# A change to a kernel

A Trainium2 kernel in Tile. Each change is traced through the code before it is run; then its result is given, and at the end why.

## The inputs

From the reference program:

~~~python
D_MODEL = 1024
BATCH = 1
SEQ = 256
DEPTH = 2
DN_ALPHA = (2.0 * DEPTH) ** 0.25
DN_BETA = (8.0 * DEPTH) ** -0.25
LN_EPS = 1e-5
NEG_INF = -1e30
D_FF = 256 * ((8 * D_MODEL // 3 + 255) // 256)
MACARON_WEIGHT = 0.5
CONV_CH = D_MODEL
CONV_WIDTH = 31
SSM_D_INNER = D_MODEL
SSM_HEAD_DIM = 64
SSM_HEADS = SSM_D_INNER // SSM_HEAD_DIM
SSM_GROUPS = 4
SSM_HEADS_PER_GROUP = SSM_HEADS // SSM_GROUPS
SSM_STATE = 128
SSM_CONV_WIDTH = 4
SSM_CHUNK = 256
SSM_CONV_DIM = SSM_D_INNER + 2 * SSM_GROUPS * SSM_STATE
NSA_HEAD_DIM = 64
NSA_HEADS = D_MODEL // NSA_HEAD_DIM
NSA_KV_HEADS = 4
NSA_GQA = NSA_HEADS // NSA_KV_HEADS
CMP_LEN = 32
CMP_STRIDE = 16
CMP_HIDDEN = 2 * NSA_HEAD_DIM
SEL_BLOCK = 64
N_SELECT = 16
WINDOW = 512
Q_BLOCK = 64
FORCED_SCORE = 1e4
ROPE_THETA = 10000.0
N_BRANCH = 3
A_IN = 2 * CONV_CH
B_IN = 2 * SSM_D_INNER + 2 * SSM_GROUPS * SSM_STATE + SSM_HEADS
C_IN = NSA_HEADS * NSA_HEAD_DIM + 6 * NSA_KV_HEADS * NSA_HEAD_DIM + 3 * NSA_HEADS
~~~

The reference program's inputs, by name, type and shape:

~~~text
x: float32 [1, 256, 1024]
c: float32 [1, 1024]
ada_w: float32 [2, 1024, 9216]
ada_b: float32 [2, 9216]
ln_g: float32 [2, 3, 1024]
ln_b: float32 [2, 3, 1024]
ffn_w_gate: float32 [2, 2, 1024, 2816]
ffn_w_up: float32 [2, 2, 1024, 2816]
ffn_w_down: float32 [2, 2, 2816, 1024]
w_in: float32 [2, 1024, 10816]
conv_a_w: float32 [2, 31, 1024]
conv_a_b: float32 [2, 1024]
norm_a_g: float32 [2, 1024]
norm_a_b: float32 [2, 1024]
w_a_out: float32 [2, 1024, 1024]
ssm_conv_w: float32 [2, 4, 2048]
ssm_conv_b: float32 [2, 2048]
ssm_dt_bias: float32 [2, 16]
ssm_a_log: float32 [2, 16]
ssm_d: float32 [2, 16]
ssm_norm_w: float32 [2, 1024]
w_b_out: float32 [2, 1024, 1024]
cmp_pe_k: float32 [2, 32, 64]
cmp_pe_v: float32 [2, 32, 64]
cmp_k_w1: float32 [2, 2048, 128]
cmp_k_w2: float32 [2, 128, 64]
cmp_v_w1: float32 [2, 2048, 128]
cmp_v_w2: float32 [2, 128, 64]
w_c_out: float32 [2, 1024, 1024]
w_o: float32 [2, 1024, 1024]
~~~

## The kernel

This version passes the check below. Parts that the changes do not touch are left out, as marked.

~~~python
from contextlib import ExitStack, contextmanager
import re
import numpy as np
import concourse.bass as bass
import concourse.tile as tile
from concourse import mybir
from concourse._compat import with_exitstack
F32 = mybir.dt.float32
F32R = mybir.dt.float32r
BF16 = mybir.dt.bfloat16
AF = mybir.ActivationFunctionType
ALU = mybir.AluOpType
AX = mybir.AxisListType
PSUM = bass.MemoryType.PSUM
P = 128
T = 256
D = 1024
KT = D // P
L = 2
# ... lines 20 to 27 left out
UNIT = 8
SPLIT = 8
GELU_C = 0.7978845608028654
VEC = {}
NVEC = 0
for _n, _w in (("ln_g", 24), ("ln_b", 24), ("conv_a_b", 8), ("norm_a_g", 8), ("norm_a_b", 8),
               ("conv_a_w", 8 * TAPS), ("ssm_conv_w", 16 * STAPS), ("ssm_conv_b", 16), ("ssm_norm_w", 8),
               ("ssm_d", 8), ("dt_bias", 1), ("a_log", 1), ("pe_k", 16), ("pe_v", 16), ("k_w2", 128), ("v_w2", 64)):
    VEC[_n] = (NVEC, _w)
# ... lines 37 to 43 stand in the diff
CSB = {}
NCSB = 0
for _n, _w in (("ident", 128), ("up", 128), ("lo", 384), ("cmp", 256)):
    CSB[_n] = (NCSB, _w)
    NCSB += _w
SETS = {}
for _i, _s in enumerate(((AF.Exp, AF.Tanh), (AF.Silu,), (AF.Sqrt,))):
# ... lines 51 to 56 left out
WAIT = 0.6
# ... lines 58 to 60 left out
    shape = tuple(shape)
    if shape not in _grids:
# ... lines 63 to 66 left out
def regroup(g, pattern, sizes):
    left, right = [re.findall(r"\([^)]*\)|\S+", side) for side in pattern.split("->")]
# ... lines 69 to 78 left out
class Buf:
    def __init__(self, pool, tag, shape, dt, name, psum):
        self.pool, self.tag, self.shape, self.dt, self.name, self.psum = pool, tag, tuple(shape), dt, name, psum
# ... lines 82 to 84 left out
        self.end = 0.0
# ... lines 86 to 90 left out
class View:
# ... lines 92 to 103 left out
    def rearrange(self, pattern, **sizes):
        return self._next(lambda a: a.rearrange(pattern, **sizes), regroup(self.g, pattern, sizes))
    def to_broadcast(self, shape):
        return self._next(lambda a: a.to_broadcast(shape), np.broadcast_to(self.g, shape))
    def bitcast(self, dt):
        return self._next(lambda a: a.bitcast(dt), self.g, dt)
    def window(self, offset, dims):
        shape = [self.shape[0]] + [n for _, n in dims]
        last = offset + sum(s * (n - 1) for s, n in dims)
# ... lines 113 to 134 left out
class Op:
    __slots__ = ("eng", "key", "cost", "fn", "seq", "deps", "users", "wait", "ready", "start", "end", "bufs", "table", "main", "lab")
class Plan:
# ... lines 138 to 141 left out
    def buf(self, pool, tag, shape, dt, name, kind=None, psum=False):
# ... lines 143 to 145 left out
    def rec(self, eng, cost, fn, outs, ins, key, table=None, extra=()):
        o = Op()
        o.eng, o.key, o.cost, o.fn, o.seq, o.table = eng, key, cost, fn, len(self.ops), table
# ... lines 149 to 181 left out
        o.ready = 0.0
# ... lines 183 to 187 left out
    def schedule(self, fifo, caps, kinds):
# ... lines 189 to 206 left out
        while len(out) < len(self.ops):
            best = None
            for e, (t, avail) in engines.items():
# ... lines 210 to 237 left out
                elif pick and e in ("ACT", "DVE"):
                    end = min(pick[0] + WAIT, pick[0] + pick[3].cost)
# ... lines 240 to 250 left out
            s, _, _, o = best
# ... lines 252 to 266 left out
            o.start, o.end = s, s + cost
            eng[0] = o.end
            if o.main:
                pos = max(pos, o.key)
            if o.eng == "DMA":
                o.end += 1.1
            out.append(o)
            for b in o.bufs:
                b.left -= 1
                b.end = max(b.end, o.end + LAT[o.eng])
                if not b.left and b.tag in caps:
                    free[b.tag].append(b.end)
                    if b.kind in kinds:
                        used[b.kind] -= 1
            for u, lat in o.users:
                u.wait -= 1
                u.ready = max(u.ready, o.end + lat)
                if not u.wait:
                    engines[u.eng][1].append(u)
        self.time = max(e[0] for e in engines.values())
        return out
RUSH = 20000
LEAD = 64
CONV = 670
# ... lines 291 to 300 stand in the diff
    TMP = 12
    RAW = 6
    WHI = 4
    WLO = 4
    def __init__(self, ctx, tc, a):
        super().__init__()
# ... lines 307 to 309 left out
        self.pools = {
            "one": pool("one", 1), "raw": pool("raw", self.RAW), "whi": pool("whi", self.WHI), "wlo": pool("wlo", self.WLO),
# ... lines 312 to 315 left out
        self.tile_no = 0
# ... lines 317 to 320 left out
        self.last = []
# ... lines 322 to 325 left out
    def key(self):
        return self.tile_no if self.keyed is None else self.keyed
# ... lines 328 to 332 left out
    def one(self, shape, name, dt=F32, tag=None):
        tag = tag or name
        self.slots[tag] = 1
        return self.buf(self.pools["one"], tag, shape, dt, name)
    def two(self, shape, name, dt=F32):
        self.slots[name] = 2
        return self.buf(self.pools["m2"], name, shape, dt, name)
    def some(self, shape, name, n):
        self.slots[name] = n
        return self.buf(self.pools[f"m{n}"], name, shape, F32, name)
    def big8(self, name, dt=F32, shape=(P, KT, T)):
        return self.buf(self.pools["b8"], "b8", shape, dt, name)
    def mm_bank(self, name="mm"):
        return self.buf(self.pools["mm"], "mm", (P, 512), F32, name, psum=True)
    def x_bank(self, name="x", kind="misc"):
        return self.buf(self.pools["x"], "x", (P, 512), F32, name, kind=kind, psum=True)
    def t256(self, name, dt=F32):
        return self.buf(self.pools["t"], "t", (P, T), dt, name)
# ... lines 351 to 353 left out
    def c(self, name):
        o, w = CST[name]
        return self.cst[:, o:o + w]
# ... lines 357 to 359 left out
    def op(self, eng, cost, fn, outs, ins, key=None, table=None, extra=()):
        return self.rec(eng, cost, fn, outs, ins, self.key() if key is None else key, table, extra)
    def mm(self, out, lhsT, rhs, start, stop, key=None):
        m, n = lhsT.n, rhs.n
        if lhsT.dt == F32:
            cost = max(n, 128 if m > 64 else 64) * 1.667e-3 + 0.005
        elif lhsT.dt == F32R:
            cost = max(n, 256 if m > 64 else 128) / 2400 + 0.0025
        else:
            cost = max(n, 64) / 2400 + 0.0025
        return self.op("PE", cost, lambda: self.nc.tensor.matmul(real(out), lhsT=real(lhsT), rhs=real(rhs),
                                                          start=start, stop=stop), [out], [lhsT, rhs], key)
    def trans(self, out, in_, ident, key=None):
# ... lines 373 to 375 left out
        return sum(0.06 for s in scalars if isinstance(s, View))
    def tt(self, out, a, b, op, key=None):
        self.op("DVE", 0.068 + 1.0417e-3 * out.n,
                lambda: self.nc.vector.tensor_tensor(real(out), real(a), real(b), op), [out], [a, b], key)
    def ts(self, out, a, s1, s2, op0, op1=None, key=None):
        rate = 1.03e-3 if a.buf.psum else 0.523e-3
        def fn():
            if s2 is None:
                self.nc.vector.tensor_scalar(real(out), real(a), real(s1), None, op0)
            else:
                self.nc.vector.tensor_scalar(real(out), real(a), real(s1), real(s2), op0, op1)
        self.op("DVE", 0.068 + rate * out.n + self.ap_cost(s1, s2), fn, [out], [a, s1, s2], key)
    def stt(self, out, a, s, b, op0, op1, key=None, accum_out=None):
# ... lines 389 to 394 left out
    def red(self, out, a, op, key=None):
        self.op("DVE", 0.068 + 1.03e-3 * a.n, lambda: self.nc.vector.tensor_reduce(real(out), real(a), AX.X, op),
                [out], [a], key)
    def recip(self, out, a, key=None):
        self.op("DVE", 0.068 + 6.25e-3 * out.n, lambda: self.nc.vector.reciprocal(real(out), real(a)), [out], [a], key)
    def cp(self, out, a, key=None):
        self.op("DVE", 0.068 + (1.03e-3 if a.buf.psum else 0.523e-3) * out.n,
                lambda: self.nc.vector.tensor_copy(real(out), real(a)), [out], [a], key)
    def act(self, out, a, f, key=None, scale=None, bias=None, accum_out=None, extra=()):
        def fn():
            k = {n: real(x) for n, x in (("scale", scale), ("bias", bias), ("accum_out", accum_out)) if x is not None}
            self.nc.scalar.activation(real(out), real(a), f, **k)
        cost = (0.05 if a.buf.psum else 0.093) + 0.8333e-3 * out.n
        cost += sum(0.093 for x in (scale, bias, accum_out) if isinstance(x, View))
        self.op("ACT", cost, fn, [out, accum_out], [a, scale, bias], key, SETS.get(f), extra)
    def zero(self, out, key=None):
        self.op("POOL", 0.04 + 0.83e-3 * out.n, lambda: self.nc.gpsimd.memset(real(out), 0.0), [out], [], key)
    def fill(self, out, x):
        self.op("DVE", 0.1, lambda: self.nc.vector.memset(real(out), x), [out], [])
    def dma(self, out, src, nbytes, key=None):
# ... lines 415 to 417 left out
    def unit(self, u, native):
        raw = self.buf(self.pools["raw"], "raw", (P, UNIT * P), F32, "raw")
        base = u * UNIT
        src = self.a["ws"][u]
# ... lines 422 to 447 left out
    def triple(self, out, wh, wl, xh, xl, start, stop, key, moving=False):
# ... lines 449 to 461 left out
    def main(self, o):
        o.main = True
        self.last.append(o)
    def pair(self, out, wh, wl, xh, start, moving=False):
# ... lines 466 to 471 left out
        self.main(self.op("PE", 2 * (n / 2400 + 0.0025), fn, [out], [wh, wl, xh], self.tile_no - 1))
    def single(self, out, wh, xl, stop, moving=False):
# ... lines 474 to 478 left out
        self.main(self.op("PE", n / 2400 + 0.0025, fn, [out], [wh, xl], self.tile_no - 1))
    def mm3(self, out, xh, xl, n):
        for k in range(n):
            i = self.tile_no
# ... lines 483 to 489 left out
    def setup(self):
        nc = self.nc
        cb = self.big8("cb", shape=(P, D))
        self.dma(cb, bass.AP(tensor=self.a["c"].tensor, offset=self.a["c"].offset, ap=[[0, P], [1, D]]), P * D * 4, -999)
        self.sc = self.one((P, D), "sc")
        self.act(self.sc, cb, AF.Silu)
        self.adab = self.one((P, L, 72), "adab")
# ... lines 497 to 502 stand in the diff
        for l in range(L):
            self.modbuf[l] = self.one((P, 72), f"modraw{l}")
            self.mod[l] = self.one((P, 72), f"mod{l}")
    def setup_late(self):
        self.cst = self.one((P, NCST), "cst")
        self.dma(self.cst, self.a["cst"], P * NCST * 4, 200)
        self.csb = self.one((P, NCSB), "csb", BF16)
        self.dma(self.csb, self.a["csb"], P * NCSB * 2, 200)
        self.oh = self.one((P, 16), "oh", F32R)
        self.act(self.oh, self.c("onehot"), AF.Copy, key=300)
    def ada_raw(self, l, i, key):
        raw = self.big8("ada", shape=(P, 2, D))
        self.dma(raw, self.a["ada"][l, i], P * 2 * D * 4, key)
        return raw
    def ada(self, l, t0, key, t1=None, raw=None):
        t1 = t0 + 1 if t1 is None else t1
        raw = raw or self.ada_raw(l, t0 // 2, key - 30)
        for j, t in enumerate((t0, t1)):
            s = slice(t, t + 1)
            self.stt(raw[:, j], raw[:, j], 1.0, self.sc, ALU.mult, ALU.mult, key=key, accum_out=self.modbuf[l][:, s])
            self.tt(self.mod[l][:, s], self.modbuf[l][:, s], self.adab[:, l, s], ALU.add, key=key)
    def modcol(self, l, sub, which):
        o = sub * 24 + which * 8
        return self.mod[l][:, o:o + 8]
    def prep_in(self, l, sub, g, b):
        new = lambda n: self.one((P, 8), n, tag=f"{n}{sub % 2}")
        A, B, ag, ab = new("A"), new("B"), new("ag"), new("ab")
        self.ts(A, self.modcol(l, sub, 1), 1.0, None, ALU.add)
        self.tt(B, A, b, ALU.mult)
        self.tt(B, B, self.modcol(l, sub, 0), ALU.add)
        self.tt(A, A, g, ALU.mult)
        self.ts(ag, g, ALPHA, None, ALU.mult)
        self.ts(ab, b, ALPHA, None, ALU.mult)
        return A, B, ag, ab
    def u_alloc(self):
        self.uh = self.big8("uh", F32R)
        self.ul = self.big8("ul", F32R)
        self.ha = self.big8("ha")
    def u_tile(self, k, xk, A, B):
        u = self.t256("u")
        self.act(self.uh[:, k], xk, AF.Identity, bias=B, scale=A)
        self.act(u, xk, AF.Identity, bias=B, scale=A)
        self.tt(self.ul[:, k], u, self.uh[:, k], ALU.subtract)
    def rstd(self, var, tag="rs"):
        sd = self.t256("sd")
        self.act(sd, var, AF.Sqrt, bias=self.eps)
        rs = self.one((P, T), tag)
        self.recip(rs, sd)
        return rs
# ... lines 552 to 562 stand in the diff
        self.vb = self.x_bank("vb", None)
    def res_add(self, d, y, gc):
        if not self.end:
            return self.res_part(d, y, gc)
        r = self.r
        add = lambda o, a, b: self.tt(o, a, b, ALU.add)
        def square(k):
            sq = self.t256("sq")
            self.act(sq, r[:, k], AF.Square)
            return sq
        with self.at(self.tile_no - RUSH if d == KT - 1 else None):
            if d > 3:
                self.tt(self.ha[:, d], self.ha[:, d], self.shift, ALU.subtract, key=self.tile_no - 30)
            self.stt(r[:, d], y, gc[:, d:d + 1], self.ha[:, d], ALU.mult, ALU.add)
            if d == 1:
                self.sum = self.t256("sum")
                add(self.sum, r[:, 0], r[:, 1])
            elif d == 2:
                add(self.sum, self.sum, r[:, 2])
            elif d == 3:
                add(self.sum, self.sum, r[:, 3])
                self.mm(self.st[:, :T], self.ones, self.sum, True, True)
                self.shift = self.one((P, T), "shift")
                self.ts(self.shift, self.st[:, :T], 2.0, None, ALU.mult)
                for k in range(4):
                    self.tt(r[:, k], r[:, k], self.shift, ALU.subtract)
                sq = [square(k) for k in range(4)]
                add(sq[0], sq[0], sq[1])
                add(sq[2], sq[2], sq[3])
                add(sq[0], sq[0], sq[2])
                self.mm(self.vb[:, :T], self.ones, sq[0], True, False)
            elif d == 4:
                self.sq = square(d)
            elif 4 < d < KT - 1:
                sq = square(d)
                add(self.sq, self.sq, sq)
                if d == 5:
                    self.sum = self.t256("sum")
                    add(self.sum, r[:, 4], r[:, 5])
                else:
                    add(self.sum, self.sum, r[:, 6])
                    self.mm(self.mb[:, :T], self.ones, self.sum, True, False)
                    self.mm(self.vb[:, :T], self.ones, self.sq, False, False)
            elif d == KT - 1:
# ... lines 607 to 644 stand in the diff
            with self.at(base + CHAIN[2] + CHAIN[3] * k):
                self.tt(r[:, k], r[:, k], self.rs, ALU.mult)
# ... lines 647 to 653 stand in the diff
            for b in banks:
                i = self.tile_no
                self.main(self.mm(b, self.wt(native=True), self.p[:, k], k == 0, k == KT - 1, key=i))
        return [self.fix(b) for b in banks]
    def fix(self, b):
        col = self.some((P, 2), "col", 8)
        self.cp(col, b[:, T:])
        t = self.t256("fix")
        self.stt(t, self.mean, col[:, 0:1], b[:, :T], ALU.mult, ALU.add)
        self.tt(t, t, self.rs, ALU.mult)
        return t, col[:, 1:2]
    def res_end(self, l, sub):
        if not self.end:
            return self.norm()
        r, mean = self.r, self.mb[:, :T]
        g = self.v("ln_g")[:, sub * 8:sub * 8 + 8]
        b = self.v("ln_b")[:, sub * 8:sub * 8 + 8]
        with self.at(self.tile_no - RUSH):
            self.act(self.warm, self.eps, AF.Sqrt, extra=[self.last[-4]])
            v = self.t256("v")
            self.act(v, mean, AF.Square)
            self.tt(v, self.vb[:, :T], v, ALU.subtract)
            rs = self.rstd(v)
        for k in range(KT):
            s = slice(k, k + 1)
            with self.at(self.tile_no - RUSH + 1 + k):
                self.tt(r[:, k], r[:, k], mean, ALU.subtract)
                self.tt(r[:, k], r[:, k], rs, ALU.mult)
                self.act(r[:, k], r[:, k], AF.Identity, bias=b[:, s], scale=g[:, s])
                self.dma(self.a["out"][:, k], r[:, k], P * T * 4)
    def prep_next(self, l, sub):
        if l == L - 1 and sub == 2:
            return
        g = self.v("ln_g")[:, sub * 8:sub * 8 + 8]
        b = self.v("ln_b")[:, sub * 8:sub * 8 + 8]
        nl, ns = (l, sub + 1) if sub < 2 else (l + 1, 0)
        self.A, self.B, self.ag, self.ab = self.prep_in(nl, ns, g, b)
    def hidden(self, f, g, u, gb=None, ub=None):
        sg = self.t256("sg")
        self.act(sg, g, AF.Silu, bias=gb)
        h = self.t256("h")
# ... lines 695 to 705 left out
    def ffn_up(self, nf, ready=None):
# ... lines 707 to 720 left out
        for k in range(KT):
# ... lines 722 to 727 left out
            if k == KT - 3:
                self.act(self.warm, self.eps, AF.Silu, extra=[self.last[-1]], key=self.tile_no - RUSH)
# ... lines 730 to 733 left out
    def ffn(self, l, sub, ada, ready=None):
        base = self.tile_no
        ada = list(ada)
        first = ADA0 if ready else ADA
        step = (2 * NF * KT + 4 * NF + 24 - first) / max(len(ada), 1)
        ada = [(base + first + i * step, x) for i, x in enumerate(ada)]
        def side():
            while ada and ada[0][0] - 30 <= self.tile_no:
                k, (al, t) = ada.pop(0)
                self.ada(al, t, k)
        nf = FIRST[2 * l + sub // 2]
        self.ffn_up(nf, ready)
        side()
        for f in range(nf, NF):
            m = self.mm_bank()
            self.proj(m[:, :T])
            self.proj(m[:, T:])
            self.hidden(f, m[:, :T], m[:, T:])
            side()
        gc = self.one((P, 8), "gc")
        for d in range(KT):
            m = self.mm_bank()
            self.mm3(m[:, :T], lambda f: self.hh[f // 8][:, f % 8], lambda f: self.hl[f // 8][:, f % 8], NF)
            if d == 0:
                self.res_begin(l, sub)
                self.ts(gc, self.modcol(l, sub, 2), 0.5, None, ALU.mult)
            self.res_add(d, m[:, :T], gc)
            side()
        while ada:
            k, (al, t) = ada.pop(0)
            self.ada(al, t, k)
        self.res_end(l, sub)
    def mixer(self, l, ada=()):
        z = self.early(4)
        self.mix_v()
        self.mix_small()
        self.mix_a(z)
        self.mix_c(l)
        self.gates("g2")
        self.mix_x()
# ... lines 774 to 786 stand in the diff
        self.V = self.one((P, 2, 512), "V")
        b = [self.x_bank(f"v{i}", None) for i in range(2)]
        late = []
        for k in range(KT):
            wh, wl = self.wt(4)
            for t in range(2):
# ... lines 793 to 800 left out
        for t in range(2):
            self.act(self.V[:, t], b[t], AF.Copy)
    def mix_small(self):
        one = self.one
        m = self.mm_bank()
        self.proj(m[:, :T])
        sm = self.t256("sm")
        self.act(sm, m[:, :T], AF.Identity, bias=self.v("dt_bias"))
        na = one((P, 1), "na")[0:16]
        self.act(na, self.v("a_log")[0:16], AF.Exp)
        self.ts(na, na, -1.0, None, ALU.mult)
        tb = self.x_bank("smt")
        for t in range(2):
            self.trans(tb[:, t * P:t * P + P], sm[:, t * P:t * P + P], self.c("ident"))
        tv = tb[:, :T].rearrange("p (t c) -> p t c", t=2)
        self.smt = smt = one((P, 2, 80), "smt")
        gate, dt, x = smt[:, :, 0:48], smt[:, :, 64:80], tv[:, :, 64:80]
        self.act(gate, tv[:, :, 0:48], AF.Tanh, scale=0.5)
        new = lambda n: one((P, 32), n).rearrange("p (t c) -> p t c", t=2)
        e, s_, p = new("spe"), new("sps"), new("spp")
        self.act(e, x, AF.Abs)
        self.act(e, e, AF.Exp, scale=-1.0)
        self.ts(dt, x, 0.0, None, ALU.max)
        self.ts(gate, gate, 0.5, 0.5, ALU.mult, ALU.add)
        self.ts(s_, e, 2.0, None, ALU.add)
# ... lines 826 to 828 left out
        self.ts(p, e, 1.0 / 15, None, ALU.mult)
# ... lines 830 to 833 left out
        self.gcm = one((P, 2, 16), "gcm")
        self.cp(self.gcm, gate.rearrange("p t (h b) -> p t h b", b=3)[:, :, :, 0])
        self.ts(self.gcm[:, 0], self.gcm[:, 0], self.c("late"), None, ALU.mult)
        with self.at(self.tile_no + 60):
            tri = self.c("tri")
            ab = self.x_bank("acs")
            self.mm(ab[0:16, :T], smt[:, 0, 64:80], tri, True, False)
            self.mm(ab[0:16, P:T], smt[:, 1, 64:80], tri[:, :P], False, True)
            acs = self.t256("acs")[0:16]
            self.ts(acs, ab[0:16, :T], na, None, ALU.mult)
            self.acr = acr = one((P, 384), "acr", F32R)
            self.zero(acr.bitcast(F32))
            for o, i in ((slice(0, T), slice(0, T)), (slice(T, 384), slice(P, T))):
                self.act(acr[0:16, o], acs[:, i], AF.Copy)
                self.tt(acr[32:48, o], acs[:, i], acr[0:16, o], ALU.subtract)
            nb = self.x_bank("nac")
            for t in range(2):
# ... lines 851 to 870 stand in the diff
        self.zero(S[64:, :1024].rearrange("p (g t) -> p g t", g=4)[:, :, T - 1:T])
        Sg = S[:, :1024].rearrange("p (i g t) -> p i g t", i=2, g=2)
        mv = m.rearrange("p (i t) -> p i t", i=2)
        for g in range(2):
            r = slice(g * 64, g * 64 + 64)
            self.act(Sg[0:64, :, g, :], mv[r], AF.Copy)
            self.cp(Sg[64:, :, g, 0:T - 1], mv[r, :, 1:])
        X = self.big8("X", shape=(P, 64, 16))
        pe = self.v("pe_v" if which else "pe_k")[:, None, :].to_broadcast([P, 64, 16])
        self.tt(X, S.window(0, [(16, 64), (2, 16)]), pe, ALU.add)
        return X
    def compress(self, X, w1):
        hb = self.x_bank("hid")
        for j in range(16):
            self.several(0.25, [(hb[w * 64:w * 64 + 64, :P], X[w][:, :, j], w1[w][:, j], j == 0, j == 15)
                                for w in range(2)])
        h = self.t256("gh")[:, :P]
        self.act(h, hb[:, :P], AF.Copy)
        t = self.t256("gt")[:, :P]
        self.tt(t, h, h, ALU.mult)
        self.ts(t, t, 0.044715, 1.0, ALU.mult, ALU.add)
        self.tt(t, t, h, ALU.mult)
        self.act(t, t, AF.Tanh, scale=GELU_C)
        self.stt(h, t, 1.0, h, ALU.add, ALU.mult)
        tb = self.x_bank("gT")
        self.trans(tb[:, :P], h, self.c("ident"))
        at = self.one((P, P), "at")
        self.ts(at, tb[:, :P], 0.5, None, ALU.mult)
# ... lines 899 to 905 stand in the diff
            for par in range(2):
                r = slice(par * 64, par * 64 + 64)
                dst = self.kcz[r, hf].window(16 * par, [(320, 2), (160, 2), (1, 16)])
                src = krc[r, 32 * hf:32 * hf + 32].rearrange("p (g n) -> p g n", g=2)[:, :, None, :]
                self.cp(dst, src.to_broadcast([64, 2, 2, 16]))
        self.vz = []
        for hf in range(2):
            ex = self.t256("ex")[:, :P]
            self.cp(ex.rearrange("p (g r n) -> p g r n", g=2, r=4),
                    at[:, 64 + 32 * hf:96 + 32 * hf].rearrange("p (g n) -> p g n", g=2)[:, :, None, :]
                    .to_broadcast([P, 2, 4, 16]))
            vb = self.x_bank("vcmp")
            self.mm(vb[:, :64], ex, self.v("v_w2"), True, True)
            vz = self.one((P, 8, 64), f"vz{hf}")
            self.tt(vz, vb[:, None, :64].to_broadcast([P, 8, 64]),
                    self.c("bmask")[:, :, None].to_broadcast([P, 8, 64]), ALU.mult)
            self.vz.append(vz)
    def mix_c(self, l):
        w1 = []
        for w in range(2):
            t = self.big8("w1", shape=(P, 16, P))
            self.dma(t, self.a["w1"][l, w], P * 16 * P * 4, key=self.tile_no - 30)
            w1.append(t)
        X = []
        for w in range(2):
            m = self.mm_bank("kc")
            self.proj(m[:, :T])
            self.proj(m[:, T:])
            X.append(self.windows(m, w))
        self.compress(X, w1)
        self.kd = self.big8("kd", shape=(P, 2, 2, 512))
        for kind in range(2):
            m = self.mm_bank("kk")
# ... lines 939 to 947 stand in the diff
        for i in range(0, KT, 2):
# ... lines 949 to 956 stand in the diff
        self.pct = []
        with self.at(pos):
            for hf in range(2):
                self.pct.append(self.attend_cmp(hf))
        steps = [(2 * i + e, t) for i in range(HEADS // 2) for t in range(2) for e in range(2)]
        self.pts = [None, None]
        span = self.tile_no - 16 - pos
        for i, (h, t) in enumerate(steps):
            with self.at(pos + 4 + i * span / len(steps)):
                self.attend_step(h, t)
    def attend_cmp(self, hf):
        two = self.two
        ident = self.c("ident")
        sb = self.x_bank("cs")
        for j in range(4):
            self.mm(sb[:, :T], self.kcz[:, hf, j * P:j * P + P], self.q[:, 4 * hf + j], j == 0, False)
        self.mm(sb[:, :T], self.cb("ident"), self.cb("cmp"), False, True)
        st = self.t256("st")
        self.act(st, sb[:, :T], AF.Copy)
        tb = self.x_bank("ct")
        for t in range(2):
            self.trans(tb[:, t * P:t * P + P], st[:, t * P:t * P + P], ident)
# ... lines 979 to 981 left out
        e = self.t256("ce")
        ev = e.rearrange("p (a n) -> p a n", n=16)
        self.tt(ev, tv, mx[:, :, None].to_broadcast([P, 16, 16]), ALU.subtract)
        self.act(e, e, AF.Exp, scale=0.125)
# ... lines 986 to 990 left out
        self.tt(ev, ev, sm[:, :, None].to_broadcast([P, 16, 16]), ALU.mult)
        pb = self.x_bank("cp")
        for t in range(2):
            self.trans(pb[:, t * P:t * P + P], e[:, t * P:t * P + P], ident)
        pct = self.one((P, T), f"pct{hf}")
        self.act(pct, pb[:, :T], AF.Copy)
        return pct
    def attend_step(self, h, t):
        two = self.two
        gates = self.smt[:, :, 0:48].rearrange("p t (h b) -> p t h b", b=3)
        idb, up, ident = self.cb("ident"), self.cb("up"), self.c("ident")
        g = h // 4
        rows = slice(h % 2 * 64, h % 2 * 64 + 64)
        kd = self.kd[rows, h // 8, (g + h) % 2]
# ... lines 1005 to 1028 left out
        pt = self.some((P, 512), "pt", 3)
# ... lines 1030 to 1045 left out
        if t:
            i = h // 2
            if 0 in NATIVE:
                self.oh_, self.ol_ = self.q, None
                self.act(self.q[:, i], self.ob[:, :T], AF.Copy)
                return
            if i == 0:
                self.oh_, self.ol_ = self.big8("oh", F32R), self.big8("ol", F32R)
            self.act(self.oh_[:, i], self.ob[:, :T], AF.Copy)
            self.tt(self.ol_[:, i], self.ob[:, :T], self.oh_[:, i], ALU.subtract)
    def mix_a(self, z):
        one = self.one
        self.ca = ca = self.big8("ca")
        cw = self.v("conv_a_w").rearrange("p (a b) -> p a b", b=TAPS)
        cbias = one((P, 8), "cbias")
        self.ts(cbias, self.v("conv_a_b"), 2.0, None, ALU.mult)
        end = self.tile_no + CONV
        for i in range(KT):
            ap = one((P, TAPS - 1 + T), f"ap{i}")
            self.zero(ap[:, :TAPS - 1])
            if i < 2:
                (y, yb), (g, gb) = z[2 * i:2 * i + 2]
                self.ts(gb, gb, 0.5, None, ALU.mult)
                self.ts(y, y, yb, None, ALU.add)
# ... lines 1070 to 1074 left out
            th = self.t256("th")
            self.act(th, g, AF.Tanh, scale=0.5, bias=gb)
            self.stt(ap[:, TAPS - 1:], th, 1.0, y, ALU.add, ALU.mult)
            k0 = self.tile_no
            lo = k0 + 8
            lo = self.convk = max(lo, getattr(self, "convk", 0)) if i else lo
            hi = lo + (end - lo) / (KT - i)
            self.convk = hi
            acc = [ca[:, i], self.t256("acc2")]
            self.act(acc[0], ap[:, :T], AF.Identity, bias=cbias[:, i:i + 1], scale=cw[:, i, 0:1], key=lo)
            self.act(acc[1], ap[:, 1:1 + T], AF.Copy, scale=cw[:, i, 1:2], key=lo)
            for j in range(2, TAPS):
                a = acc[j % 2]
                self.stt(a, ap[:, j:j + T], cw[:, i, j:j + 1], a, ALU.mult, ALU.add,
                         key=lo + (hi - lo) * j / TAPS)
            self.tt(acc[0], acc[0], acc[1], ALU.add, key=hi)
            self.act(acc[0], acc[0], AF.Copy, scale=0.5, key=hi)
    def conv_end(self):
        r = self.ca
# ... lines 1094 to 1112 stand in the diff
        for k in range(KT):
            x = r[:, k]
            t = self.t256("th")
            with self.at(pos - TAIL[3] + TAIL[4] * k):
                self.tt(x, x, rs, ALU.mult)
                self.act(x, x, AF.Identity, bias=gb[:, 8 + k:9 + k], scale=gb[:, k:k + 1])
# ... lines 1119 to 1123 left out
                self.act(hi[:, k], x, AF.Copy)
                self.tt(lo[:, k], x, hi[:, k], ALU.subtract)
        return hi, lo
    def mix_x(self):
        one = self.one
        sw = one((P, 16, STAPS), "sw")
        self.ts(sw.rearrange("p a b -> p (a b)"), self.v("ssm_conv_w"), 0.5, None, ALU.mult)
        sb = one((P, 16), "sbias")
        self.ts(sb, self.v("ssm_conv_b"), 0.5, None, ALU.mult)
        self.xs = self.big8("xs")
        self.xdt = self.big8("xdt", shape=(P, 2, D))
        bc = self.big8("bc")
        self.cbt = [None] * 4
        for i in range(16):
# ... lines 1138 to 1143 left out
            self.act(xp[:, STAPS - 1:], m[:, i % 2 * T:i % 2 * T + T], AF.Copy)
            acc = self.t256("acc")
            self.act(acc, xp[:, :T], AF.Identity, bias=sb[:, i:i + 1], scale=sw[:, i, 0:1])
            for j in range(1, STAPS):
                self.stt(acc, xp[:, j:j + T], sw[:, i, j:j + 1], acc, ALU.mult, ALU.add)
            th = self.t256("th")
            self.act(th, acc, AF.Tanh)
            o = self.xs[:, i] if i < 8 else bc[:, i - 8]
            self.stt(o, th, 1.0, acc, ALU.add, ALU.mult)
            if i < 8:
                tb = self.x_bank("xt")
                for t in range(2):
                    self.trans(tb[:, t * P:t * P + P], o[:, t * P:t * P + P], self.c("ident"))
# ... lines 1157 to 1160 left out
            elif i >= 12:
# ... lines 1162 to 1165 left out
                t = one((P, 384), f"cbt{g}")
                self.act(t, cb[:, :384], AF.Copy)
                self.cbt[g] = t
    def mix_z(self):
        self.zs = self.big8("zs")
        for i in range(0, KT, 2):
# ... lines 1172 to 1174 left out
            for j in range(2):
                zz = self.t256("zz")
                self.act(zz, m[:, j * T:j * T + T], AF.Copy, scale=0.5)
                th = self.t256("th")
                self.act(th, zz, AF.Tanh)
                self.stt(self.zs[:, i + j], th, 1.0, zz, ALU.add, ALU.mult)
    def ssd(self):
        ms = self.x_bank("ms", "tb")
        nw = self.v("ssm_norm_w")
        lo = self.cb("lo")
        idb = self.cb("ident")
        span = self.tile_no - 16 - self.ssd0
        exs = [None, None]
        for h in range(HEADS):
            with self.at(self.ssd0 + h * span / HEADS):
                i = h // 2
                eb = self.x_bank("eb", "sb")
                self.mm(eb[:, :384], self.oh[:, h:h + 1].to_broadcast([P, P]), self.acr, True, False)
                self.mm(eb[:, :P], idb, lo[:, :P], False, False)
                self.mm(eb[:, T:384], idb, lo[:, :P], False, True)
                ex = self.some((P, 512), "pt", 3)[:, :384]
                self.act(ex[:, :T], eb[:, :T], AF.Exp, bias=self.nac[:, h:h + 1])
                self.act(ex[:, T:], eb[:, T:384], AF.Exp, bias=self.nac[:, 16 + h:17 + h])
# ... lines 1198 to 1201 left out
                yb = self.x_bank("yb", "ob")
                rows = [slice(0, 64), slice(64, P)]
                col = lambda e: slice((h - 1 + e) * 64, (h + e) * 64)
                self.several(0.76, [(yb[rows[e], :T], self.xdt[:, 0, col(e)], exs[e][:, :T], True, False)
                                    for e in range(2)] +
                             [(yb[rows[e], P:T], self.xdt[:, 1, col(e)], exs[e][:, T:], False, True) for e in range(2)])
# ... lines 1208 to 1217 stand in the diff
            return self.xs, None, rs
        hi = self.big8("ybh", F32R)
        low = self.big8("ybl", F32R)
        for i in range(KT):
            x = self.xs[:, i]
            self.act(hi[:, i], x, AF.Copy, scale=nw[:, i:i + 1])
            self.stt(low[:, i], x, nw[:, i:i + 1], hi[:, i], ALU.mult, ALU.subtract)
        return hi, low, rs
    def gates(self, name):
        g = self.big8(name)
        setattr(self, name, g)
        for i in range(0, KT, 2):
# ... lines 1230 to 1232 left out
            self.act(g[:, i:i + 2], m.rearrange("p (a b) -> p a b", a=2), AF.Tanh, scale=0.5)
    def merge(self, step, yh, yl, rs=None, th=None):
        gates = getattr(self, th)
        if step == 0:
            self.mg = self.big8("mg")
        if step == 2:
            self.mgh, self.mgl = self.mg, None
            if 3 not in NATIVE:
                self.mgh = self.big8("mgh", F32R)
                self.mgl = self.big8("mgl", F32R)
        for d in range(0, KT, 2):
# ... lines 1244 to 1246 left out
            for j in range(2):
# ... lines 1248 to 1254 left out
                if rs is not None:
                    self.tt(t, t, rs, ALU.mult)
                self.tt(g, g, t, ALU.add)
                if step == 2 and 3 in NATIVE:
                    self.act(g, g, AF.Copy, scale=0.5)
                elif step == 2:
                    self.act(self.mgh[:, d + j], g, AF.Copy, scale=0.5)
                    self.stt(self.mgl[:, d + j], g, 0.5, self.mgh[:, d + j], ALU.mult, ALU.subtract)
# ... lines 1263 to 1270 left out
    def start(self):
        self.setup()
        self.x = self.big8("x")
        A = self.one((P, 8), "A", tag="A0")
        self.u_alloc()
        raws = []
        def raw(k):
            n = 2 * FIRST[0] * k - LEAD - FRONT
            raws.append(self.ada_raw(0, k, n))
            self.dma(self.x[:, k], self.a["x"][:, k], P * T * 4, n + 1)
        for k in range(NRAW):
            raw(k)
        def ready(k):
            if k + NRAW < KT:
                raw(k + NRAW)
            self.ada(0, 8 + k, -100 + k, k, raws[k])
            self.ts(A[:, k:k + 1], self.mod[0][:, 8 + k:9 + k], 1.0, None, ALU.add, key=-100 + k)
            with self.at(-100 + k):
                self.u_tile(k, self.x[:, k], A[:, k:k + 1], self.mod[0][:, k:k + 1])
            if k == KT - 1:
                for d in range(KT):
                    self.act(self.ha[:, d], self.x[:, d], AF.Copy, scale=ALPHA, key=200)
        return ready
    def load_vec(self, l):
        self.vec = self.one((P, NVEC), "vec")
        self.dma(self.vec, self.a["vec"][l], P * NVEC * 4, self.tile_no + 100)
    def run(self):
# ... lines 1298 to 1306 stand in the diff
        self.mixer(1)
        self.ffn(1, 2, pairs(1, 64, 72))
@with_exitstack
def tile_net(ctx: ExitStack, tc: tile.TileContext, aps):
    net = Net(ctx, tc, aps)
    net.run()
    net.emit()
def _consts():
    c = {}
# ... lines 1316 to 1324 stand in the diff
    sgn = np.where(i % 64 < 32, -1.0, 1.0)[:, None]
    for pos, a, b in ((np.arange(T), "cos", "sin"), (np.tile(np.arange(16) * 16 + 31, 4), "ccos", "csin")):
        ang = (pos.astype(f32)[None, :] * inv[i % 32][:, None]).astype(f32)
        c[a] = np.cos(ang.astype(np.float64))
        c[b] = np.sin(ang.astype(np.float64)) * sgn
    c["bmask"] = (i[:, None] // 16 == np.arange(8)[None, :])
# ... lines 1331 to 1334 left out
    b["ident"] = np.eye(P)
    up = np.where(i[None, :] > i[:, None], NEG, 0.0)
    z = np.zeros((P, P))
# ... lines 1338 to 1352 left out
def _pack(inp):
    inp = {k: np.asarray(v) for k, v in inp.items()}
    tiles, vecs, w1 = [], [], []
    for l in range(L):
        def ffn(i):
            g = _blocks(inp["ffn_w_gate"][l, i])
            u = _blocks(inp["ffn_w_up"][l, i])
            gu = np.stack([g, u], 1)
            n = FIRST[2 * l + i]
            tiles.append(gu[:n].reshape(2 * n, KT, P, P).transpose(1, 0, 2, 3).reshape(-1, P, P))
            tiles.append(gu[n:].reshape(-1, P, P))
            tiles.append(_blocks(inp["ffn_w_down"][l, i]).reshape(-1, P, P))
        ffn(0)
        w = inp["w_in"][l]
        aa = np.stack([_blocks(w[:, 0:1024]), _blocks(w[:, 1024:2048])], 1)
        tiles.append(aa[:2].reshape(4, KT, P, P).transpose(1, 0, 2, 3).reshape(-1, P, P))
# ... lines 1369 to 1410 left out
        vecs.append(np.concatenate([v[n] for n in VEC], 1))
        w1.append(np.stack([inp[n][l].reshape(16, P, P).transpose(1, 0, 2) for n in ("cmp_k_w1", "cmp_v_w1")]))
    ws = np.concatenate(tiles, 0)
    ws = ws.reshape(-1, UNIT, P, P).transpose(0, 2, 1, 3).reshape(-1, P, UNIT * P)
    ada = inp["ada_w"].transpose(0, 2, 1).reshape(L, 72, P, D)
    order = [t for k in range(8) for t in (8 + k, k)] + list(range(16, 72))
    ada = np.stack([ada[0][order]] + [ada[l] for l in range(1, L)])
    ada = ada.reshape(L, 36, 2, P, D).transpose(0, 1, 3, 2, 4)
# ... lines 1419 to 1444 left out
~~~

## The check

Each version is built for the chip and then run in the instruction-level simulator with its race detector on. The run must end, and the outputs must be finite and agree with the reference within bounds. A version can fail by a data race, a semaphore race, a deadlock, NaN or inf, wrong values, a read of memory that it has not written, or a refusal by the build. The simulator fills memory that was never written with NaN and refuses most reads of bytes that still belong to an earlier tile. Tile gives a tile its slot at its first write; tiles of one tag take their slots in the order in which the code first writes them, while other ready work may be reordered; a deadlock over slots is found when the kernel is built.

## Change 1, to the kernel above

~~~diff
--- before.py
+++ after.py
@@ -37,7 +37,7 @@
     NVEC += _w
 CST = {}
 NCST = 0
-for _n, _w in (("ident", 128), ("perm", 128), ("tri", 256), ("cos", 256), ("sin", 256), ("ccos", 64), ("csin", 64),
+for _n, _w in (("ident", 128), ("tri", 256), ("cos", 256), ("sin", 256), ("ccos", 64), ("csin", 64),
                ("bmask", 8), ("late", 1), ("onehot", 16)):
     CST[_n] = (NCST, _w)
     NCST += _w
@@ -291,10 +291,14 @@
 FIRST = (8, 2, 2, 2)
 CHAIN = (-8, 0, 16, 2)
 ADA = 80
+HA = 80
+SPLITA = 48
+STEP0 = 24
+COUNT = (2, 2, 2, 2, 0)
 NATIVE = (0,)
 TAIL = (60, 2, 44, 36, 4)
 FRONT = 6
-NRAW = 3
+NRAW = 2
 ADA0 = 150
 class Net(Plan):
     BIG = 10
@@ -497,6 +501,8 @@
         self.dma(self.adab, self.a["adab"], P * L * 72 * 4, -LEAD - 4)
         self.ones = self.one((P, P), "ones")
         self.fill(self.ones, 1.0 / D)
+        self.mean32 = self.one((P, P), "mean32")
+        self.fill(self.mean32, 1.0 / 32)
         self.eps = self.one((P, 1), "eps")
         self.fill(self.eps, EPS)
         self.warm = self.one((P, 1), "warm")
@@ -552,11 +558,7 @@
     def res_begin(self, l, sub):
         self.r = self.big8("r")
         self.end = l == L - 1 and sub == 2
-        if not self.end:
-            self.prep_next(l, sub)
-            self.p = self.big8("p", shape=(P, KT, T + 2))
-            self.ts(self.p[:, :, T], self.A, -1.0, None, ALU.mult)
-            self.cp(self.p[:, :, T + 1], self.B)
+        self.at_sub = l, sub
         if self.end:
             self.st = self.x_bank("st", None)
         self.mb = self.x_bank("mb", None)
@@ -607,38 +609,37 @@
                 sq = square(d)
                 self.mm(self.mb[:, :T], self.ones, r[:, d], False, True)
                 self.mm(self.vb[:, :T], self.ones, sq, False, True)
+    def part_begin(self):
+        self.prep_next(*self.at_sub)
+        self.p = self.big8("p", shape=(P, KT, T + 2))
+        self.ts(self.p[:, :, T], self.A, -1.0, None, ALU.mult)
+        self.cp(self.p[:, :, T + 1], self.B)
     def res_part(self, d, y, gc):
         r = self.r
-        add = lambda o, a, b: self.tt(o, a, b, ALU.add)
         with self.at(self.tile_no + CHAIN[0] if d == KT - 1 else None):
             self.stt(r[:, d], y, gc[:, d:d + 1], self.ha[:, d], ALU.mult, ALU.add)
-            self.act(self.p[:, d, :T], r[:, d], AF.Copy, scale=self.A[:, d:d + 1])
-            if d == KT - 1:
-                self.mm(self.mb[:, :T], self.ones, r[:, d], False, True)
-            elif d in (1, 5):
-                self.sum = self.t256("sum")
-                add(self.sum, r[:, d - 1], r[:, d])
-            elif d in (2, 3, 6):
-                add(self.sum, self.sum, r[:, d])
-            if d in (3, 6):
-                self.mm(self.mb[:, :T], self.ones, self.sum, d == 3, False)
+            if d == 3:
+                self.part_begin()
+            for k in range(0 if d == 3 else d, d + 1 if d > 2 else 0):
+                self.act(self.p[:, k, :T], r[:, k], AF.Copy, scale=self.A[:, k:k + 1])
+            if d % 4 == 3:
+                self.partial(self.mb, [r[:, k] for k in range(d - 3, d + 1)], d > 3)
     def norm(self):
         base, r = self.tile_no, self.r
         with self.at(base + CHAIN[0]):
             self.act(self.warm, self.eps, AF.Sqrt, extra=[self.last[-4]])
             mean = self.mean = self.t256("mean")
-            self.act(mean, self.mb[:, :T], AF.Copy)
+            self.act(mean, self.combine(self.mb), AF.Copy)
         sq = {}
         for k in range(KT):
             with self.at(base + CHAIN[1] + k):
                 self.tt(r[:, k], r[:, k], mean, ALU.subtract)
                 sq[k] = self.t256("sq")
                 self.act(sq[k], r[:, k], AF.Square)
-                if k % 2:
-                    self.tt(sq[k], sq[k], sq[k - 1], ALU.add)
-                    self.mm(self.vb[:, :T], self.ones, sq[k], k == 1, k == KT - 1)
+                if k % 4 == 3:
+                    self.partial(self.vb, [sq[i] for i in range(k - 3, k + 1)], k > 3)
         with self.at(base + CHAIN[1] + KT):
-            self.rs = self.rstd(self.vb[:, :T])
+            self.rs = self.rstd(self.combine(self.vb))
             self.u_alloc()
         for k in range(KT):
             s = slice(k, k + 1)
@@ -647,7 +648,7 @@
                 self.u_tile(k, r[:, k], self.A[:, s], self.B[:, s])
         for k in range(KT):
             s = slice(k, k + 1)
-            self.act(self.ha[:, k], r[:, k], AF.Identity, bias=self.ab[:, s], scale=self.ag[:, s], key=base + 40)
+            self.act(self.ha[:, k], r[:, k], AF.Identity, bias=self.ab[:, s], scale=self.ag[:, s], key=base + HA)
     def early(self, n):
         banks = [self.x_bank(f"a{i}", None)[:, :T + 2] for i in range(n)]
         for k in range(KT):
@@ -774,13 +775,20 @@
         self.attend()
         self.merge(0, self.oh_, self.ol_, th="g2")
         self.ssd0 = self.tile_no
+        ada = list(ada)
+        def side(i):
+            for j in range(COUNT[i] if ada else 0):
+                self.ada(*ada.pop(0), self.tile_no + 8 + STEP0 * j)
+        side(0)
         self.mix_z()
+        side(1)
         self.gates("g1")
+        side(2)
         self.merge(1, *self.ssd(), th="g1")
+        side(3)
         self.gates("g0")
         y = self.conv_end()
-        for i, (al, t) in enumerate(ada):
-            self.ada(al, t, self.tile_no + 16 + 16 * i)
+        side(4)
         self.merge(2, *y, th="g0")
         self.mix_out(l)
     def mix_v(self):
@@ -851,20 +859,30 @@
                 self.trans(nb[:, t * 16:t * 16 + 16], acs[:, t * P:t * P + P], self.c("ident")[0:16, 0:16])
             self.nac = one((P, 32), "nac")
             self.ts(self.nac, nb[:, :32], -1.0, None, ALU.mult)
-    def rope(self, src, n, cos, sin, out):
-        xs = self.t256("xs")[:, :n]
-        self.act(xs, src, AF.Copy)
-        rot = self.x_bank("rot")
-        self.mm(rot[:, :n], self.c("perm"), xs, True, True)
-        t2 = self.t256("t2")[:, :n]
-        self.tt(t2, rot[:, :n], sin, ALU.mult)
-        self.tt(xs, xs, cos, ALU.mult)
-        self.tt(out, xs, t2, ALU.add)
+    def rope(self, src, cos, sin, out):
+        shape = src.shape
+        rot = self.some((P, 512), "pt", 3)[:, :src.n]
+        rot = rot if len(shape) < 3 else rot.rearrange("p (a b) -> p a b", a=shape[1])
+        for b in range(4):
+            self.act(rot[b * 32:b * 32 + 32], src[(b ^ 1) * 32:(b ^ 1) * 32 + 32], AF.Copy)
+        if len(shape) == 3:
+            cos, sin = (c[:, None, :].to_broadcast(shape) for c in (cos, sin))
+        self.tt(rot, rot, sin, ALU.mult)
+        self.tt(out, src, cos, ALU.mult)
+        self.tt(out, out, rot, ALU.add)
     def several(self, cost, calls):
         def fn():
             for out, lhsT, rhs, start, stop in calls:
                 self.nc.tensor.matmul(real(out), lhsT=real(lhsT), rhs=real(rhs), start=start, stop=stop)
         self.op("PE", cost, fn, [c[0] for c in calls], [x for c in calls for x in c[1:3]])
+    def partial(self, bank, tiles, last):
+        self.several(0.51, [(bank[g * 32:g * 32 + 32, T:], self.ones[:, :32], x, not last, last)
+                            for g, x in enumerate(tiles)])
+    def combine(self, bank):
+        t = self.t256("cmb")
+        self.act(t, bank[:, T:], AF.Copy)
+        self.mm(bank[:, :T], self.mean32, t, True, True)
+        return bank[:, :T]
     def windows(self, m, which):
         S = self.big8("S", shape=(P, 1040))
         self.zero(S[:, 1024:])
@@ -899,7 +917,7 @@
         kb = self.x_bank("kcmp")
         self.mm(kb[:, :64], self.v("k_w2"), at[:, :64], True, True)
         krc = self.t256("krc")[:, :64]
-        self.rope(kb[:, :64], 64, self.c("ccos"), self.c("csin"), krc)
+        self.rope(kb[:, :64], self.c("ccos"), self.c("csin"), krc)
         self.kcz = self.big8("kcz", shape=(P, 2, 512))
         self.zero(self.kcz)
         for hf in range(2):
@@ -939,9 +957,9 @@
             s = slice(kind * T, kind * T + T)
             for i in range(2):
                 self.proj(m[:, i * T:i * T + T])
+            self.rope(m.rearrange("p (a b) -> p a b", a=2), self.c("cos"), self.c("sin"), self.kd[:, :, 0, s])
             for i in range(2):
                 kd = self.kd[:, i]
-                self.rope(m[:, i * T:i * T + T], T, self.c("cos"), self.c("sin"), kd[:, 0, s])
                 self.act(kd[64:, 1, s], kd[0:64, 0, s], AF.Copy)
                 self.act(kd[0:64, 1, s], kd[64:, 0, s], AF.Copy)
         self.q = self.big8("q")
@@ -949,8 +967,7 @@
             m = self.mm_bank("q")
             for j in range(2):
                 self.proj(m[:, j * T:j * T + T])
-            for j in range(2):
-                self.rope(m[:, j * T:j * T + T], T, self.c("cos"), self.c("sin"), self.q[:, i + j])
+            self.rope(m.rearrange("p (a b) -> p a b", a=2), self.c("cos"), self.c("sin"), self.q[:, i:i + 2])
         self.attn0 = self.tile_no
     def attend(self):
         pos = self.attn0
@@ -1094,19 +1111,23 @@
         pos = self.tile_no
         with self.at(max(self.convk + 1, pos - TAIL[0] - 2)):
             st = self.x_bank("st")
-            self.several(3.44, [(st[:, :T], self.ones, r[:, d], d == 0, d == KT - 1) for d in range(KT)])
+            for d in (0, 4):
+                self.partial(st, [r[:, d + g] for g in range(4)], d > 0)
+            mean = self.combine(st)
             gb = self.one((P, 16), "gb")
             self.ts(gb[:, 0:8], self.v("norm_a_g"), 0.5, None, ALU.mult)
             self.ts(gb[:, 8:16], self.v("norm_a_b"), 0.5, None, ALU.mult)
         var = self.x_bank("var")
+        sq = []
         for e in range(KT):
             with self.at(pos - TAIL[0] + TAIL[1] * e):
-                self.tt(r[:, e], r[:, e], st[:, :T], ALU.subtract)
-                s = self.t256("sq")
-                self.act(s, r[:, e], AF.Square)
-                self.mm(var[:, :T], self.ones, s, e == 0, e == KT - 1)
+                self.tt(r[:, e], r[:, e], mean, ALU.subtract)
+                sq.append(self.t256("sq"))
+                self.act(sq[e], r[:, e], AF.Square)
+                if e % 4 == 3:
+                    self.partial(var, sq[e - 3:], e > 3)
         with self.at(pos - TAIL[2]):
-            rs = self.rstd(var[:, :T])
+            rs = self.rstd(self.combine(var))
         if 2 not in NATIVE:
             hi = self.big8("yah", F32R)
             lo = self.big8("yal", F32R)
@@ -1208,10 +1229,12 @@
                 x = self.xs[:, i]
                 self.stt(x, x, self.v("ssm_d")[:, i:i + 1], yb[:, :T], ALU.mult, ALU.add)
                 self.tt(x, x, self.zs[:, i], ALU.mult)
-                sq = self.t256("sq")
-                self.act(sq, x, AF.Square)
-                self.mm(ms[:, :T], self.ones, sq, i == 0, i == KT - 1)
-        rs = self.rstd(ms[:, :T], "shift")
+                if i % 4 == 3:
+                    sq = [self.t256("sq") for _ in range(4)]
+                    for g in range(4):
+                        self.act(sq[g], self.xs[:, i - 3 + g], AF.Square)
+                    self.partial(ms, sq, i > 3)
+        rs = self.rstd(self.combine(ms), "shift")
         if 1 in NATIVE:
             for i in range(KT):
                 self.act(self.xs[:, i], self.xs[:, i], AF.Copy, scale=nw[:, i:i + 1])
@@ -1298,9 +1321,9 @@
         ready = self.start()
         self.load_vec(0)
         pairs = lambda l, a, b: [(l, t) for t in range(a, b, 2)]
-        self.ffn(0, 0, pairs(0, 16, 56), ready)
+        self.ffn(0, 0, pairs(0, 16, SPLITA), ready)
         self.setup_late()
-        self.mixer(0, pairs(0, 56, 64))
+        self.mixer(0, pairs(0, SPLITA, 64))
         self.ffn(0, 2, pairs(0, 64, 72) + pairs(1, 0, 32))
         self.load_vec(1)
         self.ffn(1, 0, pairs(1, 32, 64))
@@ -1316,9 +1339,6 @@
     i = np.arange(P)
     f32 = np.float32
     c["ident"] = np.eye(P)
-    pm = np.zeros((P, P))
-    pm[(i // 64) * 64 + (i % 64 + 32) % 64, i] = 1
-    c["perm"] = pm
     tri = (i[:, None] <= i[None, :]).astype(f32)
     c["tri"] = np.concatenate([tri, np.ones((P, P))], 1)
     inv = (f32(10000.0) ** (-np.arange(32, dtype=f32) / f32(32))).astype(f32)
~~~

### Trace

1. The hunks in order.
 - `CST` loses "perm" (128 columns), and `_consts` loses `pm`.
 - New constants: `HA`, `SPLITA` = 48, `STEP0`, `COUNT`; `NRAW` goes from 3 to 2.
 - New tile `mean32`, (128,128), filled with 1/32.
 - `res_begin` hands `prep_next` and `p` to `part_begin`, called at d == 3.
 - `res_part`, `norm`, `conv_end` and `ssd` swap full sums for `partial` and `combine` on banks `mb`, `vb`, `st`, `var`, `ms`.
 - The `ha` key moves to base + 80.
 - `mixer` spreads its `ada` calls with `side(i)`.
 - `rope` uses a "pt" tile and four ACT copies in place of the permutation matmul; its callers pass 3-D views.
 - `run` splits the `ada` pairs at 48.

2. Removed names. `self.c("perm")` was read in the old `rope`, which is replaced; no other printed line reads it. SBUF: "perm" gives back 512 bytes per partition and `mean32` takes 512. "pt" keeps its shape (P, 512) and its 3 slots.

3. `partial` algebra. For g = 0..3 the output is `bank[g*32:g*32+32, T:]`, with `self.ones[:, :32]` (128 by 32, value 1/1024) and x (128 by 256). Each of the 32 rows of group g receives the column sum of x_g over 1024. The second call adds four more tiles. `combine` copies 128 by 256 to `t` and multiplies by `mean32`: 128 rows times 1/32 counts each group's sum once. The result is the sum over 8 tiles divided by 1024, equal to the old mean.

4. Flags. Do four `start=True` matmuls in one bank clear each other? The Trainium skill's PSUM page puts the clear at bank × 32-partition quadrant, and the four outputs are in four different quadrants. The second call has `start=not last` = False and finds the bits of columns 256..511 set. Does a start come between? `combine`'s `True, True` into `bank[:, :T]` comes after `act(t, bank[:, T:])`, and it needs `t`, so the partials are read before. Clearing bits leaves data anyway.

5. Output start partitions are 0, 32, 64, 96. The Trainium skill's tensor-engine page gives column tile positions 0/32/64/96, taken from the output's start partition; K = 128 stays one row tile, so the row-tile collision does not apply. Whether the builder adds a narrower check for 96 is not on the page; this remains a residual risk.

6. Reads of unwritten PSUM. `combine` reads all 128 partitions of columns 256..511; four groups of 32 by 256 cover exactly that. `bank[:, :T]` is written by `mm` before `norm` copies it or `rstd` reads it. The `end` branch still uses `self.ones` on `mb[:, :T]` and never `combine`.

7. `res_part`, d = 0, 1, 2: the range is (d, 0), empty, so only `r[:, d]` is written. d = 3: `part_begin` writes `A`, `B`, `p[:, :, T]` and `p[:, :, T+1]`; then k = 0..3 copies, and a partial over r 0..3 with `last` False. d = 4, 5, 6: one copy each. d = 7: copy, and a partial over r 4..7 with `last` True. All eight `p` slabs are written before `early` reads `self.p[:, k]`.

8. `prep_next` needs modulation columns already recorded. D_FF = 2816 gives NF = 22; up takes 352 tiles, down 22 per d. For `ffn(0,0)`: 16 pairs, step (464−150)/16 = 19.6. Columns 24..39 end at pair 11, key 366, recorded once tile_no ≥ 336, before d = 0. `gc` needs 16..23, pairs 0..3. The last pair, key 444, is recorded by the tail loop at worst. Columns 40..47 therefore exist for the mixer's own gate.

9. Mixer 0: `pairs(0, 48, 64)` is 8 pairs and `COUNT` sums to 8, so all of 48..63 is recorded by `side(3)`, ahead of `mix_out` and `prep_next(0, 1)`. Columns 64..71 and layer 1's 0..31 come in `ffn(0,2)`: the needed 0..15 end at pair 11, key 80+11·19.2 = 291. `ffn(1,0)` brings 32..63; columns 32..39 are its first four pairs. With `ada=()` the list is empty and `COUNT[i] if ada else 0` pops nothing.

10. `NRAW` = 2: two raws before; `ready(k)` records raw(k+2) for k ≤ 5, so `raws[k]` and `self.x[:, k]` exist at every k, up to raw 7 at k = 5.

11. `rope`. Block b takes block b^1: 0↔1, 2↔3, which is the old permutation (i%64+32)%64. The copies cover 128 partitions of `rot[:, :src.n]` before the multiply reads it. For `m.rearrange(...)` the shape is (128, 2, 256), and `rot` becomes (128, 2, 256). The `cos`, `sin` broadcasts match. `tt(out, src, cos)` has one PSUM input; the other two have none. All inputs start at partition 0, so no quadrant mismatch. Outputs `self.kd[:, :, 0, s]` and `self.q[:, i:i+2]` have shape (128, 2, 256). ACT may read PSUM, and moving 32 partitions keeps equal counts; a 64-partition shift stands beside it in the `kd` copies. The definition of `n` is left out; elsewhere it serves as the free count.

12. ACT and DVE both read bank `m`: could they collide? The rotation multiply takes no PSUM, and Tile serializes same-bank accesses of two engines within a tensor.

13. Slots. "pt" has 3; a `rope` waits on its `m` or `kb`, on `kd`, `q` or `krc`, and `kd` and `q` need a b8 slot, while attention's "pt" users depend on `q` and come later. An `ada` raw takes a b8 slot, is filled by DMA, and frees after its two `stt` calls with no other slot needed. `ha` at base + 80 keeps `r` longer but waits only on `r`, `ag`, `ab` and its slot.

14. "t" slots: 12. `conv_end` may hold up to eight `sq`, `norm` up to eight plus `mean`, `ssd` four. Each group of four frees after one matmul op into a bank. Does anything hold that bank while waiting for a ninth tile? `st` is freed by eight subtractions that need no "t". The slot policy in `schedule` is left out, so a tighter overlap cannot be excluded but no printed cycle appears.

15. `ssd`: at i = 3 and 7 the squares read `xs` 0..3 and 4..7, each after its `zs` multiply. `conv_end`: `sq[e - 3:]` is 0..3 at e = 3 and 4..7 at e = 7. Both counts are four.

16. Weighing: no wrong value, unwritten read or missing order was found. The riskiest new access is the four-quadrant accumulation in one bank, closed by the per-quadrant start flags and `mean32`. Residual doubts are the builder's view of output partition 96 and the slot pressure on "t" and b8. The forecast is a pass.

Verdict before the run: it passes the check (chance of passing: 73 in 100).

### Result

The version passed the check.

## Why change 1 passed

A near version read memory that it had not written, or went out of bounds:

~~~text
RuntimeError: Attempt to read data for sbuf tensor mod0_139 (id: 30) accessed memory that's partially uninitialized
~~~

From that version to this one:

~~~diff
--- before.py
+++ after.py
@@ -293,7 +293,7 @@
 ADA = 80
 HA = 80
-SPLITA = 44
+SPLITA = 48
 STEP0 = 24
-COUNT = (3, 3, 2, 2, 0)
+COUNT = (2, 2, 2, 2, 0)
 NATIVE = (0,)
 TAIL = (60, 2, 44, 36, 4)
@@ -559,9 +559,5 @@
         self.r = self.big8("r")
         self.end = l == L - 1 and sub == 2
-        if not self.end:
-            self.prep_next(l, sub)
-            self.p = self.big8("p", shape=(P, KT, T + 2))
-            self.ts(self.p[:, :, T], self.A, -1.0, None, ALU.mult)
-            self.cp(self.p[:, :, T + 1], self.B)
+        self.at_sub = l, sub
         if self.end:
             self.st = self.x_bank("st", None)
@@ -614,9 +610,17 @@
                 self.mm(self.mb[:, :T], self.ones, r[:, d], False, True)
                 self.mm(self.vb[:, :T], self.ones, sq, False, True)
+    def part_begin(self):
+        self.prep_next(*self.at_sub)
+        self.p = self.big8("p", shape=(P, KT, T + 2))
+        self.ts(self.p[:, :, T], self.A, -1.0, None, ALU.mult)
+        self.cp(self.p[:, :, T + 1], self.B)
     def res_part(self, d, y, gc):
         r = self.r
         with self.at(self.tile_no + CHAIN[0] if d == KT - 1 else None):
             self.stt(r[:, d], y, gc[:, d:d + 1], self.ha[:, d], ALU.mult, ALU.add)
-            self.act(self.p[:, d, :T], r[:, d], AF.Copy, scale=self.A[:, d:d + 1])
+            if d == 3:
+                self.part_begin()
+            for k in range(0 if d == 3 else d, d + 1 if d > 2 else 0):
+                self.act(self.p[:, k, :T], r[:, k], AF.Copy, scale=self.A[:, k:k + 1])
             if d % 4 == 3:
                 self.partial(self.mb, [r[:, k] for k in range(d - 3, d + 1)], d > 3)
~~~

`prep_next(0, 0)` reads `mod0` columns 24 to 39, so their `ada` calls must be recorded before it. That rule follows from the code and the message.

Near version: `SPLITA = 44` gives 14 pairs, so with `ADA0 = 150` the step is (464−150)/14 = 22.4. Columns 38 and 39 are pair 11, key about 396.7. `side` releases them once `self.tile_no` reaches about 366.7. The `side()` after the last up pair runs at tile 352. Then `mm3` of d = 0 takes 22 tiles to 374, and `res_begin` calls `prep_next` ahead of that trip's `side()`. `prep_in` therefore reads two columns that nobody has written, likely first through `self.modcol(l, sub, 1)`. That fits `mod0_139` being only "partially uninitialized".

Passing version: 16 pairs make the step 19.625, so pair 11 has key 365.9 and is released at 335.9, before tile 352. Also `if d == 3: self.part_begin()` delays the read to tile 440, after the `side()` at 418. Either edit alone puts these writes first; each alone is not run. Columns 40 to 63 come in `ffn` or `side(0)` to `side(3)`, before `mix_out`.

On a chip. No chip run of this version is shown, and a pass in the simulator leaves that open.

The trace in hindsight. Step 8 decided it: it formed the step of 19.6, placed columns 24 to 39 at pair 11, key 366, recorded from tile 336, before d = 0. That recounts correctly, and step 9's 8 pairs against a `COUNT` sum of 8 do too. Step 7's d = 3 placement gives further slack.

Step 1 is too wide in one clause, that the callers of `rope` pass 3-D views: the call in `compress` passes the 2-D `kb[:, :64]`, which `rope` handles through `len(shape) < 3`. Nothing in the verdict rests on it.

The pass settles, for the build and simulator, the doubts over output partition 96 (step 5) and over "t" and b8 slots (steps 13 and 14). Step 8's tile counts rest partly on `ffn_up`, whose body is left out; step 14 names the slot policy as left out.

To carry over. When a change spreads recorded work differently over a loop, or moves its reader, compute the release point of the last column needed and compare it with the tile count of the last `side()` that runs before the reader is recorded.
